# A change to a kernel

A Trainium2 kernel in raw Bass for eight cores. Each change is traced through the code before it is run; then its result is given, and at the end why.

## The inputs

From the reference program:

~~~python
D_MODEL = 1024
BATCH = 1
SEQ = 512
DEPTH = 1
CHUNK = 64
EPS = 1e-6
NEG_INF = -1e30
SSD_EXPAND = 2
D_SSD = SSD_EXPAND * D_MODEL
SSD_HEAD_DIM = 64
SSD_HEADS = D_SSD // SSD_HEAD_DIM
SSD_GROUPS = 4
SSD_STATE = 128
CONV_K = 4
CONV_DIM = D_SSD + 2 * SSD_GROUPS * SSD_STATE
ATTN_HEAD_DIM = 64
ATTN_HEADS = D_MODEL // ATTN_HEAD_DIM
ATTN_KV_HEADS = 4
ROPE_DIM = ATTN_HEAD_DIM // 4
ROPE_THETA = 500000.0
IDX_HEADS = 8
IDX_DIM = 64
DSA_MAX_TOPK = 256
QBLOCK = 128
IN_SIZES = (D_SSD, CONV_DIM, SSD_HEADS,
            ATTN_HEADS * ATTN_HEAD_DIM, ATTN_KV_HEADS * ATTN_HEAD_DIM, ATTN_KV_HEADS * ATTN_HEAD_DIM,
            IDX_HEADS * IDX_DIM, IDX_DIM, IDX_HEADS,
            D_MODEL, D_MODEL)
IN_DIM = sum(IN_SIZES)
PEER_HEADS = 8
PEER_TOPK = 16
N_KEYS = 128
N_EXPERTS = N_KEYS * N_KEYS
PEER_DKEY = 128
PEER_BLOCK = 128
kernel_name = "hybrid_ssd_dsa_peer_adaln_block"
~~~

The reference program's inputs, by name, type and shape, before any split over the cores:

~~~text
x: float32 [1, 512, 1024]
c: float32 [1, 1024]
positions: int32 [1, 512]
w_ada: float32 [1, 1024, 6144]
b_ada: float32 [1, 6144]
g_norm1: float32 [1, 1024]
g_norm2: float32 [1, 1024]
w_in: float32 [1, 1024, 9320]
conv_w: float32 [1, 4, 3072]
conv_b: float32 [1, 3072]
dt_bias: float32 [1, 32]
a_log: float32 [1, 32]
d_skip: float32 [1, 32]
g_ssd: float32 [1, 2048]
q_norm_g: float32 [1, 64]
k_norm_g: float32 [1, 64]
w_ssd_br: float32 [1, 2048, 1024]
w_attn_br: float32 [1, 1024, 1024]
w_out: float32 [1, 1024, 1024]
w_peer_q: float32 [1, 1024, 1024]
peer_subkeys: float32 [1, 8, 2, 128, 64]
peer_u: float32 [1, 16384, 1024]
peer_v: float32 [1, 16384, 1024]
~~~

## The kernel

This version passes the check below. Parts that the changes do not touch are left out, as marked.

~~~python
from contextlib import ExitStack
from itertools import islice
import numpy as np
import concourse.bass as bass
from concourse import mybir
P = 128
CORES = 8
T, D = 512, 1024
OWN = T // CORES
OWN0 = T - OWN
NT, NK = T // P, D // P
EPS = 1e-6
BIG = 1e30
SSD_H, SSD_P, SSD_G, SSD_N = 32, 64, 4, 128
D_SSD = SSD_H * SSD_P
NY = D_SSD // P
GH = SSD_H // SSD_G
NX = (D_SSD + 2 * SSD_G * SSD_N) // P
CONV_K = 4
AH, KVH, DH = 16, 4, 64
HH = AH // 2
IH = 8
# ... lines 23 to 30 left out
CW = 512
# ... lines 32 to 34 left out
THIRD = 2 * D
# ... lines 36 to 42 left out
OWN_PRODUCTS = ("z0", "z1", "gs", "ga")
# ... lines 44 to 48 left out
def unit_names():
    u = []
# ... lines 51 to 61 stand in the diff
    u += [("br_a", j) for j in range(8)] + [("br_s", j) for j in range(16)]
    u += [("out", 4 * n + j) for n, j in OUT_UNITS] + [("pq", j) for j in range(8)]
    return u
SIDE = [("br_a", 7), ("out", OUT_UNITS[0][1]), ("out", OUT_UNITS[1][1])]
ALL_UNITS = unit_names()
UNITS = [u for u in ALL_UNITS if u not in SIDE]
UNIT_AT = {n: i for i, n in enumerate(UNITS)}
VEC_ORDER = {u: i for i, u in enumerate(u for u in UNITS if u[0] == "ada0")}
ROW_ORDER = {u: i for i, u in enumerate(u for u in UNITS if u[0] == "row")}
SPLIT = {u: i for i, u in enumerate(u for u in UNITS if u[0] == "b" or u[0].startswith("xs"))}
KV_ORDER = {u: i for i, u in enumerate(u for u in UNITS if u[0] == "kv")}
PE_UNITS = [u for u in ALL_UNITS if u not in SPLIT and u not in VEC_ORDER and u not in ROW_ORDER and u not in KV_ORDER]
# ... lines 74 to 80 stand in the diff
    def __init__(self, eng, sem):
        self.eng, self.sem, self.n = eng, sem, 0
# ... lines 83 to 86 left out
    def wait(self, behind=0):
        if self.n > behind:
            self.eng.wait_ge(self.sem, self.n - behind)
def build(nc, A):
    F, R, U32, I32 = mybir.dt.float32, mybir.dt.float32r, mybir.dt.uint32, mybir.dt.int32
# ... lines 92 to 94 left out
    def at(name, shape, kb, dt=F):
        return nc.alloc_sbuf_tensor_at(name, shape, dt, offset=BASE + int(kb * KB))
    cpos = [64 * KB]
    def const(name, shape, dt=F):
        n = 4 * int(np.prod(shape[1:]))
        t = nc.alloc_sbuf_tensor_at(name, shape, dt, offset=BASE + cpos[0])
        cpos[0] += (n + 31) // 32 * 32
        assert cpos[0] <= 85 * KB, name
        return t
    hTh, hTl = at("hTh", [P, NK, T], 0, R), at("hTl", [P, NK, T], 16, R)
    ring = at("ring", [P, RING, UW], 32)
    ident, ones, tri, after = const("ident", [P, P]), const("ones", [P, P]), const("tri", [P, P]), const("after", [P, P])
    fold = const("fold", [P, P])
    eps = const("eps", [P, 1])
    iota16 = const("iota16", [P, PK])
    mod, cT = const("mod", [P, NK, 2]), const("cT", [P, NK])
    part, a1 = const("part", [P, 2, 2]), const("a1", [P, NK])
    pack = const("pack", [P, PACK_W])
    field = {n: pack[:, o:o + w] for n, o, w in PACK_AT}
# ... lines 114 to 123 stand in the diff
    side0 = nc.alloc_sbuf_tensor_at("side0", [P, UW], F, offset=BASE + cpos[0])
    dt, ad, w_small = const("dt", [P, NT, SSD_H]), const("ad", [P, NT, SSD_H]), const("w_small", [P, NK, NSMALL])
    sm = const("sm", [P, 96])
    xT = at("xT", [P, NK, T], 85)
    acc = at("acc", [P, 2, AC // 2], 133)
    cTz = at("cTz", [P, NK, 32], 143)
    xsq = at("xsq", [P, NK, T], 101)
    rms = at("rms", [P, 2, T], 149)
    xdec = at("xdec", [P, NT, CW], 85)
    btok = at("btok", [P, NT, SSD_G, SSD_N], 101)
# ... lines 134 to 140 stand in the diff
    st, xsk = at("st", [P, CW], 141), at("xsk", [P, CW], 143)
    mT = at("mT", [P, SSD_H, OWN], 149)
    kk = at("kk", [P, NT, KVH + 1, DH], 157)
    qq = at("qq", [P, HH + IH // 2, DH], 162)
    vt = at("vt", [P, NT, KVH * DH], 165)
# ... lines 146 to 155 left out
    ctok = at("ctok", [P, CW], 192)
    cacC = at("cacC", [P, SSD_G, OWN], 190)
# ... lines 158 to 160 left out
    hsq = at("hsq", [P, NT * KVH + HH, DH], 196)
    rot = at("rot", [P, 4, 32, ROT], 202)
    spl = at("spl", [P, 4, P], 141)
    rl = at("rl", [P, 4, T], 149)
    sco, work = at("sco", [P, T], 196), at("work", [P, T], 198)
# ... lines 166 to 172 stand in the diff
    x1, h2h, h2T = at("x1", [P, CW], 165), at("h2h", [P, CW], 167), at("h2T", [P, 4, P], 169)
    x1sq = at("x1sq", [P, CW], 171)
    subk = at("subk", [P, PH, NKEYS], 149)
    pq, pqT = at("pq", [P, CW], 171), at("pqT", [P, QH, P], 173)
# ... lines 177 to 190 left out
    rows = [at(f"row{i}", [P, D], kb) for i, kb in enumerate(row_kb)]
    NB, OVER_RING = len(row_kb), len(row_kb) - RING
    ctx = ExitStack()
    with ctx:
        bank = [ctx.enter_context(nc.psum_tensor(f"bank{i}", [P, 512], F)) for i in range(8)]
# ... lines 196 to 200 left out
        first_in, small_in = sem("first_in"), sem("small_in")
# ... lines 202 to 205 left out
        kv_hi, kv_lo = sem("kv_hi"), sem("kv_lo")
        late_in, row_mm, row_out, row_added = sem("late_in"), sem("row_mm"), sem("row_out"), sem("row_added")
        row_scaled, h_hi = sem("row_scaled"), sem("h_hi")
        h_lo, w_hi, w_lo = sem("h_lo"), sem("w_hi"), sem("w_lo")
        sq_done, sq_pair, ssq_done, mean_done = sem("sq_done"), sem("sq_pair"), sem("ssq_done"), sem("mean_done")
        root_done, h_ready = sem("root_done"), sem("h_ready")
        kv_done, kv_out, small_done, small_out = sem("kv_done"), sem("kv_out"), sem("small_done"), sem("small_out")
        qi_done, qi_out, q_done, q_out = sem("qi_done"), sem("qi_out"), sem("q_done"), sem("q_out")
        rope_arg, rope_done, k_ready, q_ready = sem("rope_arg"), sem("rope_done"), sem("k_ready"), sem("q_ready")
        sp_dve, sp_act, ad_done = sem("sp_dve"), sem("sp_act"), sem("ad_done")
        c_done, c_first, c_conv, c_ready = sem("c_done"), sem("c_first"), sem("c_conv"), sem("c_ready")
# ... lines 217 to 219 left out
        tp_done, tp_out = sem("tp_done"), sem("tp_out")
# ... lines 221 to 232 left out
        sc_done, sc_out = sem("sc_done"), sem("sc_out")
        idx_ready, side_in, gexp_done, dot_done = sem("idx_ready"), sem("side_in"), sem("gexp_done"), sem("dot_done")
# ... lines 235 to 241 stand in the diff
            product_done[name] = (own_done, b + 1)
        def unit(u):
            return side[SIDE.index(u)][:] if u in SIDE else ring[:, UNIT_AT[u] % RING]
        def wait_unit(eng, u):
            if u in SIDE:
                eng.wait_ge(side_in, 16 * len(SIDE))
                return
            i = UNIT_AT[u]
            eng.wait_ge(unit_in[i % RING], 16 * (i // RING + 1))
        def lo_hi(t, h):
            return t[64 * h:64 * h + 64]
        @block.sync
        def _(sp):
            sp.dma_start(cT[:], A["cT"]).then_inc(c_in, 16)
            def load(i):
                if i >= RING:
                    old = UNITS[i - RING]
                    if old in VEC_ORDER:
                        sp.wait_ge(ada_used, VEC_ORDER[old] + 1)
                    elif old in ROW_ORDER:
                        sp.wait_ge(row_added, ROW_ORDER[old] + 1)
                    elif old in KV_ORDER:
                        sp.wait_ge(kv_lo, KV_ORDER[old] + 1)
                    elif old in SPLIT:
                        sp.wait_ge(w_lo, SPLIT[old] + 1)
                    elif old in PE_ORDER:
                        sp.wait_ge(unit_used, PE_ORDER[old] + 1)
                    else:
                        sp.wait_ge(*product_done[old[0]])
                sp.dma_start(ring[:, i % RING], A["units"][i]).then_inc(unit_in[i % RING], 16)
            x3 = A["xT"].rearrange("p (k t) -> p k t", k=NK)
            for k in range(0, NK, 2):
                sp.dma_start(xT[:, k:k + 2], x3[:, k:k + 2]).then_inc(x_in[k // 2], 16)
# ... lines 275 to 299 stand in the diff
                    sp.wait_ge(cb_done, 1)
                    sp.wait_ge(w_done, 1)
                    for n, u in enumerate(SIDE):
                        sp.dma_start(side[n][:], A["side"][n]).then_inc(side_in, 16)
                if UNITS[i] == ("pq", 0):
                    sp.wait_ge(y_out, SSD_G)
                    sp.dma_start(subk[:], A["subkeys"].rearrange("p (h n) -> p h n", n=NKEYS)).then_inc(subk_in, 16)
                load(i)
            sp.wait_ge(out_made, 1)
            sp.dma_start(A["out"], outh[:]).then_inc(out_done, 16)
            sp.wait_ge(out_done, 16)
        @block.gpsimd
        def _(pool):
# ... lines 313 to 328 left out
            pool.sem_inc(consts_made, 1)
            def low_part(u):
                m = SPLIT[u]
                pool.wait_ge(w_hi, m + 1)
                pool.tensor_tensor(wlo[m % 2][:], unit(u), whi[:, m % 2].bitcast(F), ALU.subtract).then_inc(w_lo, 1)
            for u in UNITS:
                if u in SPLIT:
                    low_part(u)
                elif u in ROW_ORDER:
                    row, k = u[1] // NK, u[1] % NK
                    if k == 0:
# ... lines 340 to 344 left out
                        pool.tensor_scalar(ada[:], unit(u), cT[:, 0:1], 0.0, ALU.mult, ALU.add).then_inc(row_added, 1)
                    else:
                        pool.wait_ge(row_scaled, ROW_ORDER[u] - row)
                        pool.wait_ge(row_added, ROW_ORDER[u])
                        pool.tensor_tensor(ada[:], ada[:], unit(u), ALU.add).then_inc(row_added, 1)
# ... lines 350 to 365 left out
        def _(act):
            step = Steps(act, act_step)
            act.wait_ge(c_in, 16)
            act.activation(cT[:], cT[:], ACT.Silu).then_inc(cond_done, 1)
            for k in range(NK):
                if k % 2 == 0:
                    act.wait_ge(x_in[k // 2], 16)
                act.activation(xsq[:, k], xT[:, k], ACT.Square).then_inc(sq_done, 1)
# ... lines 374 to 376 left out
            act.activation(rms[:, 0], bank[7][:], ACT.Sqrt, scale=1.0 / D, bias=eps[:]).then_inc(root_done, 1)
            def high_part(u):
                m = SPLIT[u]
                wait_unit(act, u)
                if m >= 2:
                    act.wait_ge(tile_done, m - 1)
                elif m:
                    act.wait_ge(kv_done, NK // 2 - 1 + NT)
                else:
                    act.wait_ge(kv_done, NK // 2 - 1)
                act.activation(whi[:, m % 2], unit(u), ACT.Copy).then_inc(w_hi, 1)
            tile_unit = list(SPLIT)
            def kv_high(j):
                wait_unit(act, ("kv", j))
                if j >= 2:
                    act.wait_ge(kv_done, j - 1)
                act.activation(whi[:, j % 2], unit(("kv", j)), ACT.Copy).then_inc(kv_hi, 1)
            for n in range(NK // 2):
                act.wait_ge(ada_used, 4 * n + 4)
                act.activation(acc[:, n % 2], bank[5 + n % 2][:, 0:AC // 2], ACT.Copy).then_inc(ada_out, 1)
                act.wait_ge(mod_out, n + 1)
                for k in (2 * n, 2 * n + 1):
                    act.activation(xT[:, k], xT[:, k], ACT.Copy, scale=a1[:, k:k + 1]).then_inc(x_scaled, 1)
                if n == 0:
                    kv_high(0)
                for k in (2 * n, 2 * n + 1):
                    act.wait_ge(h_ready, k + 1)
                    act.activation(hTh[:, k], xT[:, k], ACT.Copy).then_inc(h_hi, 1)
# ... lines 405 to 444 stand in the diff
                if n >= 2:
                    act.wait_ge(silu_done, n - 1)
                act.activation(cacc[:, n % 2], bank[n % 2][:], ACT.Identity, scale=convw[:, m, 3:4],
                               bias=convb[:, m:m + 1]).then_inc(tile_first, 1)
                if 0 < n < len(tile_unit) - 2:
                    high_part(tile_unit[n + 2])
            def silu(n):
                act.wait_ge(conv_done, n + 1)
                if n >= 6:
                    act.wait_ge(xt_done, n - 5)
                act.activation(bT[:, n] if n < 4 else xsl[:, n % 2], cacc[:, n % 2], ACT.Silu).then_inc(silu_done, 1)
            tp_dst = [kT[:, 0], kT[:, 1], kiT[:], qT[:].rearrange("p j c -> p (j c)"), qiT[:].rearrange("p j c -> p (j c)")]
            tp_dst += [btok[:, k].rearrange("p g n -> p (g n)") for k in range(NT)]
            def tp_evac(n):
# ... lines 459 to 477 stand in the diff
                if j % NK:
                    wait_unit(act, ("row", j))
                    act.activation(unit(("row", j)), unit(("row", j)), ACT.Copy, scale=cT[:, j % NK:j % NK + 1]).then_inc(row_scaled, 1)
# ... lines 481 to 484 left out
            for h in range(2):
                act.activation(lo_hi(eacs, h), lo_hi(bank[3], h)[:, 96 + 16 * h:112 + 16 * h], ACT.Exp).then_inc(suf_exp, 1)
# ... lines 487 to 491 left out
            def state_copy(g):
# ... lines 493 to 495 left out
                act.activation(st[:], bank[5][:], ACT.Copy).then_inc(st_out, 1)
            def y_square(g):
# ... lines 498 to 501 left out
                act.activation(ysq[p0], y[p0, CW * (g % 2):CW * (g % 2) + CW], ACT.Square,
                               accum_out=sm[p0, 64 + g:65 + g]).then_inc(ysq_done, 1)
            def y_sqrt(g):
                p0 = slice(64 * (g // 2), 64 * (g // 2) + 64)
                act.wait_ge(ysq_done, g + 1)
                act.activation(sm[p0, 72 + g:73 + g], sm[p0, 64 + g:65 + g], ACT.Sqrt, scale=1.0 / CW, bias=eps[p0]).then_inc(root_done, 1)
            def y_transposed(g):
                act.wait_ge(yt_done, g + 1)
                act.activation(yT[:, 4 * g:4 * g + 4].rearrange("p j t -> p (j t)"), bank[6][:, 0:256], ACT.Copy).then_inc(yt_out, 1)
# ... lines 511 to 514 left out
            for t in range(NY):
                a = t - ATTN0
                if 0 <= a < HH:
# ... lines 518 to 520 left out
                    act.activation(pexp[:, a % 2], pm[:, a % 2], ACT.Exp, bias=sm[:, 16 + a:17 + a],
                                   accum_out=sm[:, 24 + a:25 + a]).then_inc(exp_done, 1)
                if a == HH + 1:
                    act.wait_ge(quarters_done, 1)
                    act.activation(attnT[:].rearrange("p j c -> p (j c)"), bank[4][:], ACT.Copy).then_inc(quarters_out, 1)
# ... lines 526 to 589 left out
            for s in range(SLOTS):
# ... lines 591 to 594 left out
                act.activation(place[:, s % 8], fold[:, 0:OWN], ACT.Copy, scale=coef[:, s:s + 1]).then_inc(placed, 1)
        @block.vector
        def _(dve):
            step = Steps(dve, dve_step)
            def do(ins):
                step(ins)
                step.wait()
            def normalise(k):
                step(dve.tensor_tensor(xT[:, k], xT[:, k], rms[:, 1], ALU.mult))
            def kv_low(j):
                dve.wait_ge(kv_hi, j + 1)
                dve.tensor_tensor(wlo[j % 2][:], unit(("kv", j)), whi[:, j % 2].bitcast(F), ALU.subtract).then_inc(kv_lo, 1)
            def h_tiles(n):
# ... lines 608 to 613 left out
                dve.sem_inc(mod_out, 1)
                for k in (2 * n, 2 * n + 1):
                    dve.wait_ge(x_scaled, k + 1)
                    dve.scalar_tensor_tensor(xT[:, k], mask[:], mod[:, k, 0:1], xT[:, k], ALU.mult, ALU.add).then_inc(h_ready, 1)
                if n == 0:
                    kv_low(0)
                for k in (2 * n, 2 * n + 1):
                    dve.wait_ge(h_hi, k + 1)
                    dve.tensor_tensor(hTl[:, k], xT[:, k], hTh[:, k].bitcast(F), ALU.subtract).then_inc(h_lo, 1)
            do(dve.memset(cTz[:], 0.0))
            dve.wait_ge(cond_done, 1)
            dve.tensor_copy(cTz[:, :, 0:1], cT[:].unsqueeze(2)).then_inc(cond_done, 1)
            for k in range(0, NK, 2):
                dve.wait_ge(sq_done, k + 2)
                dve.tensor_tensor(xsq[:, k], xsq[:, k], xsq[:, k + 1], ALU.add).then_inc(sq_pair, 1)
            dve.wait_ge(root_done, 1)
# ... lines 630 to 636 stand in the diff
                    normalise(2 * n + 2)
                    normalise(2 * n + 3)
                    kv_low(n + 1)
            do(dve.tensor_copy(posf[:], posi[:]))
# ... lines 641 to 655 left out
            dve.sem_inc(rope_arg, 2)
            NKH = NT * KVH
            def head_norm(blocks, c0, n, gain):
                for x3, c in blocks:
                    m = x3.shape[1]
                    step(dve.tensor_tensor(hsq[:, c:c + m], x3, x3, ALU.mult))
                step.wait()
                do(dve.tensor_reduce(sm[:, c0:c0 + n], hsq[:, c0:c0 + n], AX.X, ALU.add))
                do(dve.tensor_scalar(sm[:, c0:c0 + n], sm[:, c0:c0 + n], 1.0 / DH, EPS, ALU.mult, ALU.add))
                dve.sem_inc(mean_done, 1)
                dve.wait_ge(root_done, 2 if c0 == 0 else 3)
                do(dve.reciprocal(sm[:, c0:c0 + n], sm[:, 32 + c0:32 + c0 + n]))
                for x3, c in blocks:
                    m = x3.shape[1]
                    step(dve.tensor_tensor(x3, x3, sm[:, c:c + m].unsqueeze(2).to_broadcast([P, m, DH]), ALU.mult))
                step.wait()
                for x3, c in blocks:
                    step(dve.tensor_tensor(x3, x3, gain[:].unsqueeze(1).to_broadcast([P, x3.shape[1], DH]), ALU.mult))
                step.wait()
            def rope(blocks):
                for x3, t, r0 in blocks:
                    n = x3.shape[1]
                    cs, sn = (tab[:, t].unsqueeze(1).to_broadcast([P, n, ROT]) for tab in (cosT, sinT))
                    t1, t2 = x3[:, :, 0:ROT], x3[:, :, ROT:2 * ROT]
                    for k, (x, tab) in enumerate(((t1, cs), (t2, sn), (t2, cs), (t1, sn))):
                        step(dve.tensor_tensor(rot[:, k, r0:r0 + n], x, tab, ALU.mult))
                step.wait()
                for x3, t, r0 in blocks:
                    n = x3.shape[1]
                    step(dve.tensor_tensor(x3[:, :, 0:ROT], rot[:, 0, r0:r0 + n], rot[:, 1, r0:r0 + n], ALU.subtract))
                    step(dve.tensor_tensor(x3[:, :, ROT:2 * ROT], rot[:, 2, r0:r0 + n], rot[:, 3, r0:r0 + n], ALU.add))
                step.wait()
            dve.wait_ge(kv_out, 2 * NT)
            head_norm([(kk[:, t, 0:KVH], KVH * t) for t in range(NT)], 0, NKH, kg)
            dve.wait_ge(rope_done, 2)
            dve.wait_ge(small_out, 2)
            rope([(kk[:, t], t, (KVH + 1) * t) for t in range(NT)])
            dve.sem_inc(k_ready, 1)
# ... lines 694 to 701 left out
            dve.sem_inc(sp_dve, 1)
# ... lines 703 to 710 left out
            do(dve.scalar_tensor_tensor(ad[:], dt[:], -1.0, alog[:].unsqueeze(1).to_broadcast([P, NT, SSD_H]), ALU.mult, ALU.mult))
            step(dve.tensor_copy(adz[:, 0:NT - 1], ad[:, 0:NT - 1]))
            do(dve.tensor_copy(adz[0:64, NT - 1], ad[0:64, NT - 1]))
# ... lines 714 to 734 stand in the diff
                for k in range(1, CONV_K):
                    ins = dve.scalar_tensor_tensor(cacc[:, n % 2, k:], bank[n % 2][:, 0:T - k], convw[:, m, 3 - k:4 - k],
                                                   cacc[:, n % 2, k:], ALU.mult, ALU.add)
                    if k < CONV_K - 1:
                        do(ins)
                    else:
                        ins.then_inc(conv_done, 1)
            def index_scores():
# ... lines 743 to 749 left out
                dve.sem_inc(ixs_done, 1)
            def index_mask():
                dve.wait_ge(fold_done, 1)
                do(dve.tensor_tensor(sco[:], bank[6][:], mask[:], ALU.mult))
                dve.sem_inc(ixm_done, 1)
# ... lines 755 to 762 left out
            def select():
# ... lines 764 to 770 left out
                do(dve.tensor_scalar(eqm[:], mask[:], -1.0, BIG, ALU.add, ALU.mult))
                do(dve.tensor_tensor(mb[:], mb[:], eqm[:], ALU.min))
            def mod_row(row, b, n):
# ... lines 774 to 781 stand in the diff
            conv(3)
# ... lines 783 to 788 left out
            dve.sem_inc(w_done, 1)
            def own_pairs():
# ... lines 791 to 793 left out
                for g in range(SSD_G):
                    dve.wait_ge(seg_exp, g + 1)
                    m8 = mT[64:128, GH * g:GH * g + GH]
                    dve.tensor_tensor(m8, m8, cbm[64:128, g].unsqueeze(1).to_broadcast([64, GH, OWN]), ALU.mult).then_inc(m_done, 1)
            def state_in(n):
# ... lines 799 to 812 left out
                dve.sem_inc(xt_out, 1)
# ... lines 814 to 816 left out
            def y_in(g):
                p0, c, _ = group(g)
# ... lines 819 to 823 left out
                dve.sem_inc(y_out, 1)
                dve.wait_ge(own_out, q + 1)
                dve.tensor_tensor(y[p0, c], y[p0, c], z[p0, c], ALU.mult).then_inc(yz_done, 1)
            def y_norm(g):
                p0, c, (ss, ms, rt, rs) = group(g)
                dve.wait_ge(root_done, g + 4)
# ... lines 830 to 959 left out
        def _(pe):
# ... lines 961 to 970 left out
            def free(name, j, ins):
                ins.then_inc(product_done[name][0] if LAST[name] == (name, j) else unit_used, 1)
            def pair(name, j, units, lhs, b, width=CW):
                wait_unit(pe, (name, j))
                n = UW // (2 * width)
                w = unit((name, j)).rearrange("p (k h c) -> p k h c", k=n, h=2)
                for a in range(n):
                    k = n * (j % units) + a
                    for h in range(2):
                        ins = pe.matmul(lo_hi(b, h)[:, 0:width], lhs(k), w[:, a, h], start=(k == 0), stop=(k == n * units - 1))
                free(name, j, ins)
            own = lambda k: xT[:, k, OWN0:T]
            def ada_unit(n, i):
                wait_unit(pe, ("ada0", 4 * n + i))
                w = unit(("ada0", 4 * n + i)).rearrange("p (f k c) -> p f k c", f=2, k=2)
                for f in range(2):
# ... lines 987 to 990 left out
            def ada_group(n):
                if n >= 2:
                    pe.wait_ge(mod_out, n - 1)
                for i in range(4):
                    ada_unit(n, i)
            def mod_cols(n):
                pe.wait_ge(ada_out, n + 1)
# ... lines 998 to 1027 stand in the diff
                pair("qi", j, 4, own, bank[5], 256)
            pe.wait_ge(small_in, 16)
            for t in range(NT):
                for k in range(NK):
                    ins = pe.matmul(bank[4][:, 96 * t:96 * t + 96], xT[:, k, t * P:(t + 1) * P], w_small[:, k, 0:96],
                                    start=(k == 0), stop=(k == NK - 1))
            for h in range(2):
                for k in range(NK):
# ... lines 1036 to 1052 stand in the diff
                if n == 0:
                    pe.wait_ge(h_lo, NK)
                pe.wait_ge(w_lo, n + 1)
                hi, lo = (w.rearrange("p (k c) -> p k c", k=NK) for w in (whi[:, n % 2], wlo[n % 2][:]))
                for k in range(NK):
                    for i, (w, a) in enumerate(((hi, hTh), (hi, hTl), (lo, hTh))):
                        ins = pe.matmul(bank[n % 2][:], w[:, k], a[:, k], start=(k == 0 and i == 0), stop=(k == NK - 1 and i == 2))
                ins.then_inc(tile_done, 1)
            def prep_t(n):
                o = bank[TP_BANK[n]]
                if n == 2:
                    for t in range(NT):
                        for e in range(2):
                            ins = pe.matmul(lo_hi(o, e)[:, t * P:(t + 1) * P], kk[:, t, KVH], ident[:], start=True, stop=True)
                elif n < 5:
                    for i in range((4, 4, 0, 4, 2)[n]):
                        src = kk[:, i, 2 * n:2 * n + 2] if n < 2 else qq[:, 2 * i:2 * i + 2] if n == 3 else qq[:, HH + 2 * i:HH + 2 * i + 2]
                        ins = pe.transpose(o[:, i * P:(i + 1) * P], src.rearrange("p h d -> p (h d)"), ident[:])
                else:
                    pe.wait_ge(seg_exp, n - 4)
                    for g in range(SSD_G):
# ... lines 1074 to 1105 stand in the diff
                          start=(u == 0), stop=(u == NT - 1))
            for h in range(2):
                ins = pe.matmul(lo_hi(bank[3], h)[:, 0:P], tri[64:128, 64:128], ad[64:128].rearrange("p t h -> p (t h)"),
# ... lines 1109 to 1124 left out
            def state(g):
# ... lines 1126 to 1128 left out
                else:
                    pe.wait_ge(tp_out, 9)
# ... lines 1131 to 1154 left out
            def scores(n):
                if n:
                    pe.wait_ge(pt_out, n)
                else:
                    pe.wait_ge(tp_out, 9)
# ... lines 1160 to 1168 left out
            def values(n):
                pe.wait_ge(pt_out, n + 1)
                e, j = n % 2, n // 2
                for h in range(2):
                    o = lo_hi(bank[7], h)[:, (4 * e + j) * DH:(4 * e + j + 1) * DH]
                    kv = 2 * h + e
# ... lines 1175 to 1184 left out
            for t in range(NY):
# ... lines 1186 to 1204 left out
                    x_t(t - 1)
                if t >= 7 and t % 4 == 3:
                    y_t((t - 7) // 4)
                if t and t % 4 == 0:
                    pe.wait_ge(own_out, t // 4)
                if t == 0:
                    pe.wait_ge(h_hi, NK + 1)
                for j in (2 * (t % 4), 2 * (t % 4) + 1):
                    pair(OWN_PRODUCTS[t // 4], j, 8, lambda k: own_h[:, k], bank[3])
                if t in ROW_TILES:
                    if t == ROW_TILES[0]:
                        pe.wait_ge(tp_out, 9)
                    else:
                        pe.wait_ge(yt_out, t // 4 - 1)
                    mod_row(ROW_TILES.index(t), 6)
                if 0 <= a < HH:
# ... lines 1221 to 1257 left out
            pe.matmul(bank[3][:, 0:1], fold[:], sm[:, 81:82], start=False, stop=True).then_inc(ss2_done, 1)
# ... lines 1259 to 1309 left out
def lay_out(inp):
    a = {k: np.asarray(v) for k, v in inp.items()}
    col = lambda v: np.ascontiguousarray(v.reshape(-1, P).T)
# ... lines 1313 to 1315 left out
    def tiles(w):
        return [w[:, P * j:P * j + P].reshape(NK, P, P).transpose(1, 0, 2).reshape(P, UW) for j in range(4)]
    def pair(lo, hi):
        width = lo.shape[1]
        n = UW // (2 * width)
        w = np.stack([lo, hi], axis=1)
        return [w[n * P * j:n * P * (j + 1)].reshape(n, P, 2, width).transpose(1, 0, 2, 3).reshape(P, UW)
                for j in range(w.shape[0] // (n * P))]
# ... lines 1324 to 1329 left out
    parts = {"kv": block(cols(C_K)), "qi": halves(cols(C_QI)), "q": halves(wq), "c": block(cols(C_C)), "b": tiles(cols(C_B)),
             "gs": halves(cols(C_G, D)), "ga": halves(cols(C_G + D, D)), "br_s": halves(a["w_ssd_br"][0]),
             "br_a": halves(a["w_attn_br"][0]), "out": [u for i in range(2) for u in pair(*(a["w_out"][0][:, c + 256 * i:c + 256 * i + 256] for c in (0, CW)))]}
# ... lines 1333 to 1336 left out
    for i in range(2):
        parts[f"z{i}"] = pair(cols(C_Z + CW * i), cols(C_Z + D + CW * i))
    w_ada = a["w_ada"][0]
    first = w_ada[:, :THIRD].reshape(4, 2, P, 2, NK // 2, 2, P).transpose(4, 0, 2, 1, 5, 3, 6)
# ... lines 1341 to 1354 stand in the diff
        "U": a["peer_u"][0], "V": a["peer_v"][0],
    }
    shared = {k: np.ascontiguousarray(v) for k, v in shared.items()}
    x, pos = a["x"][0], a["positions"][0]
    maps = []
    for c in range(CORES):
        n = OWN * (c + 1)
        window = np.zeros((T, D), x.dtype)
        window[T - n:] = x[:n]
        at = np.zeros(T, pos.dtype)
        at[T - n:] = pos[:n]
        inside = np.zeros((1, T), np.float32)
# ... lines 1367 to 1376 stand in the diff
    from concourse.bass_utils import run_bass_kernel_spmd
    maps = lay_out(inputs)
    nc = bacc.Bacc("TRN2", target_bir_lowering=False, num_devices=CORES)
    aps = {n: nc.dram_tensor(n, v.shape, mybir.dt.from_np(v.dtype), kind="ExternalInput").ap() for n, v in maps[0].items()}
# ... lines 1381 to 1385 left out
~~~

## The check

Each version is built for the chip and then run in the instruction-level simulator with its race detector on. The run must end, and the outputs must be finite and agree with the reference within bounds. A version can fail by a data race, a semaphore race, a deadlock, NaN or inf, wrong values, a read of memory that it has not written, or a refusal by the build. The simulator fills memory that was never written with NaN and refuses most reads of bytes that still belong to an earlier tile.

## Change 1, to the kernel above

~~~diff
--- before.py
+++ after.py
@@ -51,11 +51,9 @@
     for k in range(NK // 2):
         u += [("kv", k)] * (k > 0) + [("ada0", 4 * k + i) for i in range(4)] + [("kv", k)] * (k == 0)
     rows = iter([("row", j) for j in range(4 * NK)])
-    u += [("qi", j) for j in range(4)]
-    u += [("q", j) for j in range(8)] + [("c", j) for j in range(4)]
     tiles = iter([("b", j) for j in range(4)] + [(f"xs{b}", j) for b in range(SSD_G) for j in range(4)])
-    u += [next(tiles), next(tiles)]
-    u += [next(tiles), next(tiles), next(tiles), next(rows), next(tiles), next(rows)]
+    u += [("qi", j) for j in range(4)] + [next(tiles)] + [("q", j) for j in range(4)] + [next(tiles)] + [("q", j) for j in range(4, 8)]
+    u += [("c", 0), ("c", 1), next(tiles), ("c", 2), ("c", 3), next(tiles), next(tiles), next(rows), next(tiles), next(rows)]
     for t in range(NY):
         own = OWN_PRODUCTS[t // 4]
         u += list(islice(tiles, 1)) + [(own, 2 * (t % 4)), (own, 2 * (t % 4) + 1)] + list(islice(rows, 2))
@@ -74,7 +72,7 @@
 LAST = {u[0]: u for u in PE_UNITS}
 PE_ORDER = {u: i for i, u in enumerate(u for u in PE_UNITS if LAST[u[0]] != u)}
 PACK = (("b_ada", 2 * NK), ("g1", NK), ("conv_w", NX * CONV_K), ("conv_b", NX), ("dt_bias", SSD_H), ("a_log", SSD_H),
-        ("d_skip", SSD_H), ("q_g", DH), ("k_g", DH), ("mask_t", NT), ("pos", NT + 1))
+        ("d_skip", SSD_H), ("q_g", DH), ("k_g", DH), ("mask_t", NT), ("pos", NT + 1), ("mask", T))
 PACK_AT = [(n, sum(w for _, w in PACK[:i]), w) for i, (n, w) in enumerate(PACK)]
 PACK_W = sum(w for _, w in PACK)
 class Steps:
@@ -114,10 +112,10 @@
     bada, g1 = field["b_ada"].rearrange("p (k i) -> p k i", i=2), field["g1"]
     convw, convb = field["conv_w"].rearrange("p (m k) -> p m k", k=CONV_K), field["conv_b"]
     dtb, alog, dskip, qg, kg = (field[n] for n in ("dt_bias", "a_log", "d_skip", "q_g", "k_g"))
-    maskt, posi = field["mask_t"], field["pos"].bitcast(I32)
+    maskt, mask, posi = field["mask_t"], field["mask"], field["pos"].bitcast(I32)
     gssd = const("gssd", [P, D_SSD // 2])
     posf = const("posf", [P, NT + 1])
-    mask, own_h = const("mask", [P, T]), const("own_h", [P, NK, OWN])
+    own_h = const("own_h", [P, NK, OWN])
     cosT, sinT = const("cosT", [P, NT + 1, ROT]), const("sinT", [P, NT + 1, ROT])
     wS, eacs = const("wS", [P, NT, SSD_H]), const("eacs", [P, SSD_H // 2])
     wi = const("wi", [P, IH // 2])
@@ -134,7 +132,8 @@
     bT = at("bT", [P, SSD_G, T], 109)
     cacc, xsl = at("cacc", [P, 2, T], 93), at("xsl", [P, 2, T], 97)
     yT = at("yT", [P, NY, OWN], 125)
-    gt1, sh2 = at("gt1", [P, CW], 129), at("sh2", [P, CW], 131)
+    rows1 = at("rows1", [P, 2, CW], 129)
+    gt1, sh2 = rows1[:, 0], rows1[:, 1]
     whi = at("whi", [P, 2, UW], 117, R)
     wlo = [at("wlo0", [P, UW], 137, R), at("wlo1", [P, UW], 145, R)]
     ada = at("ada", [P, UW], 133)
@@ -166,7 +165,8 @@
     selm, eqm, cum = at("selm", [P, T], 200), at("eqm", [P, T], 202), at("cum", [P, T], 204)
     pm, pexp, pts = at("pm", [P, 2, T], 196), at("pexp", [P, 2, T], 200), at("pts", [P, 2, NT, P], 109)
     ytmp, ysq = at("ytmp", [P, CW], 204), at("ysq", [P, CW], 204)
-    sc2, gt2, g2, xh = (at(n, [P, CW], 157 + 2 * i) for i, n in enumerate(("sc2", "gt2", "g2", "xh")))
+    rows2 = at("rows2", [P, 4, CW], 157)
+    sc2, gt2, g2, xh = (rows2[:, i] for i in range(4))
     attnT = at("attnT", [P, 4, P], 194)
     side = [at("side1", [P, UW], 175), side0, at("side2", [P, UW], 113)]
     mg, mgt, mgT = at("mg", [P, CW], 173), at("mgt", [P, CW], 175), at("mgT", [P, 4, P], 178)
@@ -235,7 +235,7 @@
         gelu_done, coef_done = sem("gelu_done"), sem("coef_done")
         placed, row_used, out_made, out_done = sem("placed"), sem("row_used"), sem("out_made"), sem("out_done")
         block = ctx.enter_context(nc.Block())
-        N_FIRST, N_LATE = 2, 13
+        N_LATE = 3
         product_done = {"qi": (qi_done, 1), "q": (q_done, 1), "c": (c_done, 1),
                         "br_s": (brs_done, 1), "br_a": (bra_done, 1), "out": (o_done, 1)}
         for b, name in enumerate(OWN_PRODUCTS):
@@ -275,25 +275,16 @@
             for i in range(4):
                 load(i)
             sp.dma_start(pack[:], A["pack"]).then_inc(first_in, 16)
-            sp.dma_start(mask[:], A["mask"].partition_broadcast(P)).then_inc(first_in, 16)
-            early = UNIT_AT["kv", 3] + 1
+            early = UNIT_AT["ada0", 2 * NK - 1] + 1
             for i in range(4, early):
                 load(i)
             sp.dma_start(w_small[:], A["w_small"].rearrange("p (k c) -> p k c", k=NK)).then_inc(small_in, 16)
-            def half_rows(t, n, r, done):
-                for h in range(2):
-                    sp.dma_start(lo_hi(t, h), A[n][2 * r + h:2 * r + h + 1, :].partition_broadcast(64)).then_inc(done, 16)
             for i in range(early, len(UNITS)):
-                if UNITS[i] == ("c", 0):
-                    half_rows(gssd, "g_ssd", 0, late_in)
-                    half_rows(gt1, "b_rows", 0, late_in)
-                    half_rows(sh2, "b_rows", 1, late_in)
-                if UNITS[i] == ("xs1", 1):
+                if UNITS[i] == ("z0", 0):
                     sp.wait_ge(tp_out, 5)
-                    half_rows(sc2, "b_rows", 2, late_in)
-                    half_rows(gt2, "b_rows", 3, late_in)
-                    half_rows(g2, "g2", 0, late_in)
-                    sp.dma_start(xh[:], A["xh"]).then_inc(late_in, 16)
+                    sp.dma_start(gssd[:], A["g_ssd"]).then_inc(late_in, 16)
+                    sp.dma_start(rows1[:], A["rows1"].rearrange("p (r c) -> p r c", r=2)).then_inc(late_in, 16)
+                    sp.dma_start(rows2[:], A["rows2"].rearrange("p (r c) -> p r c", r=4)).then_inc(late_in, 16)
                 if UNITS[i] == ("xs2", 0):
                     sp.wait_ge(tp_out, 9)
                     sp.wait_ge(ix_done, 4)
@@ -405,40 +396,29 @@
                 if n + 1 < NK // 2:
                     kv_high(n + 1)
             act.activation(own_h[:], xT[:, :, OWN0:], ACT.Copy).then_inc(h_hi, 1)
-            act.wait_ge(rope_arg, 2)
-            act.activation(cosT[:], cosT[:], ACT.Sin).then_inc(rope_done, 1)
-            act.activation(sinT[:], sinT[:], ACT.Sin).then_inc(rope_done, 1)
+            high_part(tile_unit[0])
             for t in range(NT):
                 act.wait_ge(kv_done, NK // 2 + t)
                 act.activation(kk[:, t, 0:KVH].rearrange("p h d -> p (h d)"), bank[t][:, 0:256], ACT.Copy).then_inc(kv_out, 1)
                 act.activation(vt[:, t], bank[t][:, 256:512], ACT.Copy).then_inc(kv_out, 1)
+            high_part(tile_unit[1])
+            act.wait_ge(rope_arg, 2)
+            act.activation(cosT[:], cosT[:], ACT.Sin).then_inc(rope_done, 1)
+            act.activation(sinT[:], sinT[:], ACT.Sin).then_inc(rope_done, 1)
+            act.wait_ge(qi_done, 1)
+            act.activation(qq[:, HH:].rearrange("p h d -> p (h d)"), bank[5][:, 0:256], ACT.Copy).then_inc(qi_out, 1)
+            act.wait_ge(mean_done, 1)
+            act.activation(sm[:, 32:48], sm[:, 0:16], ACT.Sqrt).then_inc(root_done, 1)
             sm4 = bank[4][:, 0:NT * 96].rearrange("p (t c) -> p t c", t=NT)
             act.wait_ge(small_done, 1)
+            act.activation(kk[:, :, KVH], sm4[:, :, SSD_H:96], ACT.Copy).then_inc(small_out, 1)
             act.activation(dt[:], sm4[:, :, 0:SSD_H], ACT.Copy).then_inc(small_out, 1)
-            act.activation(kk[:, :, KVH], sm4[:, :, SSD_H:96], ACT.Copy).then_inc(small_out, 1)
-            act.wait_ge(mean_done, 1)
-            act.activation(sm[:, 32:48], sm[:, 0:16], ACT.Sqrt).then_inc(root_done, 1)
-            act.wait_ge(qi_done, 1)
-            act.activation(qq[:, HH:].rearrange("p h d -> p (h d)"), bank[5][:, 0:256], ACT.Copy).then_inc(qi_out, 1)
             act.activation(wi[:], bank[5][:, 256:260], ACT.Copy, scale=float(IH ** -0.5)).then_inc(qi_out, 1)
             act.wait_ge(sp_dve, 1)
             act.activation(spl[:, 0], spl[:, 1], ACT.Exp, scale=-1.0).then_inc(sp_act, 1)
             act.activation(alog[:], alog[:], ACT.Exp).then_inc(sp_act, 1)
             act.wait_ge(sp_dve, 2)
             act.activation(spl[:, 2], spl[:, 2], ACT.Ln).then_inc(sp_act, 1)
-            act.wait_ge(q_done, 1)
-            act.activation(qq[:, 0:HH].rearrange("p h d -> p (h d)"), bank[6][:], ACT.Copy).then_inc(q_out, 1)
-            act.wait_ge(c_done, 1)
-            act.activation(ctok[:], bank[1][:], ACT.Copy).then_inc(c_first, 1)
-            act.wait_ge(mean_done, 2)
-            act.activation(sm[:, 48:56], sm[:, 16:24], ACT.Sqrt).then_inc(root_done, 1)
-            high_part(tile_unit[0])
-            high_part(tile_unit[1])
-            act.wait_ge(c_done, 2)
-            for f in range(SSD_G):
-                m = NX - SSD_G + f
-                act.activation(cacC[:, f], bank[7][:, f * P + 64:f * P + P], ACT.Identity, scale=convw[:, m, 3:4],
-                               bias=convb[:, m:m + 1]).then_inc(c_first, 1)
             def first_tap(n):
                 m = NY + n if n < 4 else n - 4
                 act.wait_ge(tile_done, n + 1)
@@ -459,19 +439,32 @@
                 act.wait_ge(tp_done, n + 1)
                 w = 256 if n == 4 else 512
                 act.activation(tp_dst[n], bank[TP_BANK[n]][:, 0:w], ACT.Copy).then_inc(tp_out, 1)
+            first_tap(0)
+            high_part(tile_unit[2])
             for n in range(3):
                 tp_evac(n)
+            act.wait_ge(q_done, 1)
+            act.activation(qq[:, 0:HH].rearrange("p h d -> p (h d)"), bank[6][:], ACT.Copy).then_inc(q_out, 1)
+            act.wait_ge(mean_done, 2)
+            act.activation(sm[:, 48:56], sm[:, 16:24], ACT.Sqrt).then_inc(root_done, 1)
+            first_tap(1)
+            act.wait_ge(c_done, 1)
+            act.activation(ctok[:], bank[3][:], ACT.Copy).then_inc(c_first, 1)
+            tp_evac(3)
+            tp_evac(4)
+            act.wait_ge(c_done, 2)
+            for f in range(SSD_G):
+                m = NX - SSD_G + f
+                act.activation(cacC[:, f], bank[7][:, f * P + 64:f * P + P], ACT.Identity, scale=convw[:, m, 3:4],
+                               bias=convb[:, m:m + 1]).then_inc(c_first, 1)
+            silu(0)
+            silu(1)
             act.wait_ge(c_conv, SSD_G)
             act.activation(cC[:], cacC[:], ACT.Silu).then_inc(c_ready, 1)
-            first_tap(0)
-            tp_evac(3)
-            tp_evac(4)
-            high_part(tile_unit[2])
-            silu(0)
             for n in range(4):
                 act.wait_ge(ix_done, n + 1)
                 act.activation(rl[:, n], bank[2 + n][:], ACT.Relu, scale=DH ** -0.5).then_inc(rl_done, 1)
-            for n in range(1, 4):
+            for n in range(2, 4):
                 first_tap(n)
                 silu(n)
             def scaled_row(j):
@@ -630,7 +623,7 @@
             do(dve.reciprocal(rms[:, 1], rms[:, 0]))
             normalise(0)
             normalise(1)
-            dve.wait_ge(first_in, 16 * N_FIRST)
+            dve.wait_ge(first_in, 16)
             for n in range(NK // 2):
                 h_tiles(n)
                 if n + 1 < NK // 2:
@@ -714,21 +707,6 @@
             dve.sem_inc(ad_done, 1)
             dve.tensor_tensor(rr[64:128], tri[64:128, 64:128].unsqueeze(1).to_broadcast([64, SSD_H, OWN]),
                               ad[64:128, 3].unsqueeze(2).to_broadcast([64, SSD_H, OWN]), ALU.mult).then_inc(ad_done, 1)
-            dve.wait_ge(q_out, 1)
-            head_norm([(qq[:, 0:HH], NKH)], NKH, HH, qg)
-            dve.wait_ge(qi_out, 2)
-            rope([(qq[:], NT, (KVH + 1) * NT)])
-            dve.sem_inc(q_ready, 1)
-            for f in range(SSD_G):
-                m = NX - SSD_G + f
-                dve.wait_ge(c_first, 1 + SSD_G)
-                for k in range(1, CONV_K):
-                    ins = dve.scalar_tensor_tensor(cacC[:, f], bank[7][:, f * P + 64 - k:f * P + P - k],
-                                                   convw[:, m, 3 - k:4 - k], cacC[:, f], ALU.mult, ALU.add)
-                    if k < CONV_K - 1:
-                        do(ins)
-                    else:
-                        ins.then_inc(c_conv, 1)
             def conv(n):
                 m = NY + n if n < 4 else n - 4
                 dve.wait_ge(tile_first, n + 1)
@@ -774,8 +752,23 @@
                 dve.wait_ge(row_mm, n)
                 dve.tensor_tensor(row[:], bank[b][:], row[:], ALU.add).then_inc(row_out, 1)
             conv(0)
+            dve.wait_ge(q_out, 1)
+            head_norm([(qq[:, 0:HH], NKH)], NKH, HH, qg)
+            dve.wait_ge(qi_out, 2)
+            rope([(qq[:], NT, (KVH + 1) * NT)])
+            dve.sem_inc(q_ready, 1)
+            conv(1)
+            for f in range(SSD_G):
+                m = NX - SSD_G + f
+                dve.wait_ge(c_first, 1 + SSD_G)
+                for k in range(1, CONV_K):
+                    ins = dve.scalar_tensor_tensor(cacC[:, f], bank[7][:, f * P + 64 - k:f * P + P - k],
+                                                   convw[:, m, 3 - k:4 - k], cacC[:, f], ALU.mult, ALU.add)
+                    if k < CONV_K - 1:
+                        do(ins)
+                    else:
+                        ins.then_inc(c_conv, 1)
             index_scores()
-            conv(1)
             conv(2)
             index_mask()
             top_rounds(0, 2)
@@ -998,30 +991,39 @@
                 for i in range(2):
                     ins = pe.transpose(bank[5 + n % 2][:, AC // 2 + i * P:AC // 2 + i * P + P], acc[:, n % 2, i * P:i * P + P], ident[:])
                 ins.then_inc(mod_mm, 1)
-            def kv(k, ts):
+            def kv(k, passes):
                 j = k // 2
                 hi, lo = (w.rearrange("p (k c) -> p k c", k=2)[:, k % 2] for w in (whi[:, j % 2], wlo[j % 2][:]))
-                pe.wait_ge(h_lo, k + 1)
-                pe.wait_ge(kv_lo, j + 1)
-                for t in ts:
-                    c = slice(t * P, t * P + P)
-                    for i, (a, w) in enumerate(((hTh, hi), (hTh, lo), (hTl, hi))):
-                        ins = pe.matmul(bank[t][:], a[:, k, c], w, start=(k == 0 and i == 0), stop=(k == NK - 1 and i == 2))
-                    if k == NK - 1:
-                        ins.then_inc(kv_done, 1)
+                pe.wait_ge(kv_hi, j + 1)
+                pe.wait_ge(h_hi, k + 1)
+                for i in passes:
+                    a, w = ((hTh, hi), (hTh, lo), (hTl, hi))[i]
+                    if i == 2:
+                        pe.wait_ge(h_lo, k + 1)
+                    elif i == 1:
+                        pe.wait_ge(kv_lo, j + 1)
+                    for t in range(NT):
+                        ins = pe.matmul(bank[t][:], a[:, k, t * P:(t + 1) * P], w, start=(k == 0 and i == 0), stop=(k == NK - 1 and i == 2))
+                        if k == NK - 1 and i == 2:
+                            ins.then_inc(kv_done, 1)
                 return ins
             pe.wait_ge(cond_done, 2)
             ada_group(0)
             mod_cols(0)
-            for n in range(NK // 2):
-                kv(2 * n, range(NT))
+            kv(0, range(3))
+            ada_group(1)
+            kv(1, (0,))
+            mod_cols(1)
+            kv(1, (1, 2)).then_inc(kv_done, 1)
+            for n in range(1, NK // 2):
                 if n + 1 < NK // 2:
                     ada_group(n + 1)
-                ins = kv(2 * n + 1, (0, 1))
+                kv(2 * n, (0,))
                 if n + 1 < NK // 2:
                     mod_cols(n + 1)
-                ins = kv(2 * n + 1, (2, 3))
-                if n < NK // 2 - 1:
+                kv(2 * n, (1, 2))
+                ins = kv(2 * n + 1, range(3))
+                if n + 1 < NK // 2:
                     ins.then_inc(kv_done, 1)
             pe.wait_ge(mod_out, NK // 2)
             for j in range(4):
@@ -1036,17 +1038,6 @@
                     ins = pe.matmul(lo_hi(bank[5], h)[:, 256:260], own(k), w_small[:, k, 96 + 4 * h:100 + 4 * h],
                                     start=(k == 0), stop=(k == NK - 1))
             ins.then_inc(small_done, 1)
-            for j in range(8):
-                pair("q", j, 8, own, bank[6])
-            pe.wait_ge(root_done, 1)
-            pe.wait_ge(kv_out, 4)
-            for j in range(NK // 2):
-                wait_unit(pe, ("c", j))
-                w = unit(("c", j)).rearrange("p (k c) -> p k c", k=2)
-                for a in range(2):
-                    k = 2 * j + a
-                    ins = pe.matmul(bank[1][:], xT[:, k, T - P:T], w[:, a], start=(k == 0), stop=(k == NK - 1))
-                free("c", j, ins)
             def tile(n):
                 if n >= 2:
                     pe.wait_ge(conv_done, n - 1)
@@ -1074,32 +1065,43 @@
                         ins = pe.transpose(o[:, g * P:(g + 1) * P], bT[:, g, (n - 5) * P:(n - 4) * P], ident[:])
                 ins.then_inc(tp_done, 1)
             pe.wait_ge(kv_out, 2 * NT)
+            tile(0)
             pe.wait_ge(small_out, 2)
             pe.wait_ge(k_ready, 1)
             for n in range(3):
                 prep_t(n)
+            for j in range(8):
+                pair("q", j, 8, own, bank[6])
+            tile(1)
+            pe.wait_ge(tp_out, 2)
+            for j in range(NK // 2):
+                wait_unit(pe, ("c", j))
+                w = unit(("c", j)).rearrange("p (k c) -> p k c", k=2)
+                for a in range(2):
+                    k = 2 * j + a
+                    ins = pe.matmul(bank[3][:], xT[:, k, T - P:T], w[:, a], start=(k == 0), stop=(k == NK - 1))
+                free("c", j, ins)
+            pe.wait_ge(q_ready, 1)
+            pe.wait_ge(qi_out, 2)
+            prep_t(3)
+            prep_t(4)
+            pe.wait_ge(root_done, 1)
             pe.wait_ge(c_first, 1)
             for f in range(SSD_G):
                 ins = pe.transpose(bank[7][:, f * P:(f + 1) * P], ctok[:, f * P:(f + 1) * P], ident[:])
             ins.then_inc(c_done, 1)
-            tile(0)
-            pe.wait_ge(q_ready, 1)
-            pe.wait_ge(qi_out, 2)
-            prep_t(3)
-            prep_t(4)
+            tile(2)
             pe.wait_ge(tp_out, 5)
             for n in range(4):
                 e = slice(64 * (n % 2), 64 * (n % 2) + 64)
                 for h in range(2):
                     ins = pe.matmul(lo_hi(bank[2 + n], h), qiT[e, n // 2, 64 * h:64 * h + 64], kiT[e], start=True, stop=True)
                 ins.then_inc(ix_done, 1)
-            tile(1)
+            tile(3)
             pe.wait_ge(c_conv, SSD_G)
             pe.wait_ge(rl_done, 4)
-            tile(2)
             pe.wait_ge(ixs_done, 1)
             pe.matmul(bank[6][:], fold[:], sco[:], start=True, stop=True).then_inc(fold_done, 1)
-            tile(3)
             pe.wait_ge(ad_done, 1)
             for u in range(NT):
                 pe.matmul(bank[2][:, 0:P], (ones if u else after)[:], adz[:, u:u + NT].rearrange("p t h -> p (t h)"),
@@ -1341,14 +1343,15 @@
     parts["ada0"] = [first[n, i].reshape(P, UW) for n in range(NK // 2) for i in range(4)]
     parts["row"] = [w_ada[P * k:P * k + P, THIRD + UW * i:THIRD + UW * i + UW] for i in range(4) for k in range(NK)]
     small = np.concatenate([cols(C_DT, SSD_H), cols(C_KI, DH), cols(C_WI, IH)], axis=1)
+    by_half = lambda v: np.repeat(v.reshape(2, -1), OWN, axis=0)
+    b_rows = a["b_ada"][0, THIRD:].reshape(4, D)
     wide = lambda v: np.broadcast_to(v.reshape(1, -1), (P, v.size))
     packed = {
         "b_ada": a["b_ada"][0, :THIRD].reshape(2, NK, P).transpose(2, 1, 0).reshape(P, 2 * NK), "g1": col(a["g_norm1"][0]),
         "conv_w": a["conv_w"][0].reshape(CONV_K, NX, P).transpose(2, 1, 0).reshape(P, NX * CONV_K), "conv_b": col(a["conv_b"][0]),
         "dt_bias": wide(a["dt_bias"]), "a_log": wide(a["a_log"]), "d_skip": wide(a["d_skip"]), "q_g": wide(a["q_norm_g"]), "k_g": wide(a["k_norm_g"])}
     shared = {
-        "cT": col(a["c"][0]), "b_rows": a["b_ada"][0, THIRD:].reshape(8, CW), "g2": a["g_norm2"].reshape(2, CW),
-        "g_ssd": a["g_ssd"].reshape(2, D_SSD // 2),
+        "cT": col(a["c"][0]), "g_ssd": by_half(a["g_ssd"]), "rows1": np.concatenate([by_half(b_rows[i]) for i in (0, 1)], axis=1),
         "w_small": small.reshape(NK, P, NSMALL).transpose(1, 0, 2).reshape(P, NK * NSMALL),
         "units": np.stack([parts[n][j] for n, j in UNITS]), "side": np.stack([parts[n][j] for n, j in SIDE]),
         "subkeys": a["peer_subkeys"][0].transpose(1, 3, 0, 2).reshape(P, PH * NKEYS),
@@ -1367,10 +1370,10 @@
         inside[:, T - n:] = 1
         own = np.concatenate([at[OWN0:], at[OWN0:]])
         half = x[n - OWN:n].reshape(OWN, 2, CW).transpose(1, 0, 2).reshape(P, CW)
-        maps.append({**shared, "xh": np.ascontiguousarray(half), "xT": np.ascontiguousarray(window.T.reshape(NK, P, T).transpose(1, 0, 2).reshape(P, NK * T)),
-                     "pack": np.ascontiguousarray(np.concatenate([packed[n] if n in packed else col(inside[0]) if n == "mask_t" else
-                                                                  np.concatenate([col(at), own[:, None]], axis=1).view(np.float32) for n, _ in PACK], axis=1)),
-                     "mask": inside})
+        late = np.concatenate([by_half(b_rows[2]), by_half(b_rows[3]), by_half(a["g_norm2"]), half], axis=1)
+        maps.append({**shared, "rows2": np.ascontiguousarray(late), "xT": np.ascontiguousarray(window.T.reshape(NK, P, T).transpose(1, 0, 2).reshape(P, NK * T)),
+                     "pack": np.ascontiguousarray(np.concatenate([packed[n] if n in packed else col(inside[0]) if n == "mask_t" else wide(inside) if n == "mask" else
+                                                                  np.concatenate([col(at), own[:, None]], axis=1).view(np.float32) for n, _ in PACK], axis=1))})
     return maps
 def kernel(**inputs):
     import concourse.bacc as bacc
~~~

### Trace

1. Hunks in order.
- Units: `b0`..`b3` are interleaved among the `q` and `c` units.
- `PACK` gains `mask`; `mask` becomes a view of `pack`, and only `own_h` remains of the old const pair.
- `gt1`/`sh2` become views of `rows1` (129 KB). `sc2, gt2, g2, xh` become views of `rows2` (157 KB).
- `N_FIRST` goes and `N_LATE` becomes 3.
- SP: one `pack` load, new `early`, and three late loads at `("z0", 0)`.
- ACT: `high_part(0)`/`(1)` move up. The `bank[5]` copy moves ahead of the `small_done` wait. `first_tap(0)`/`(1)` move ahead of the `q`/`c` evacuations. `c` now comes from `bank[3]`.
- DVE: `first_in` is 16; the q head norm and the c conv move behind `conv(0)` and `conv(1)`.
- PE: `kv` runs in passes, `tile(0)` comes before `q`, `tile(1)` before `c`, and `tile(2)`/`tile(3)` move.
- Host: packed layouts to match.

2. Ring order. k=0 gives ada0..3, kv0; the later k give kv, then four ada. That makes 20 units. Then qi are 20-23, b0 24, q0-3 25-28, b1 29, q4-7 30-33, c0 34, c1 35, b2 36, c2 37, c3 38, b3 39, xs0_0 40. `ring` at 32 KB with 4 KB units ends where consts begin at 64 KB, so eight slots fit (the definition of `RING` is left out). Load 29 needs unit 21 (qi1) released, which PE does before `tile(0)`. Load 36 (b2) needs unit 28 (q3). Does ACT's `high_part(tile_unit[2])` block the `q` products? PE reaches `q` needing `k_ready`, `small_out` 2 and `kv_out`, all given earlier, so q3 is released and b2 arrives. Load 39 needs q5, likewise free.

3. `kv_done` count. `kv(1, (1, 2)).then_inc` gives 1, n=1 gives 2, n=2 gives 3. For n=3 only the last k with i=2 increments, once per t, giving 7. `high_part(0)` waits for 3, so j=2, the last user of slot 0, is done. `high_part(1)` waits for 3+4=7, so j=3 is done with slot 1. The pool's `low_part` waits `w_hi`, which follows those. The slots are sound.

4. kv passes. Pass 0 waits `kv_hi` and `h_hi`, pass 1 `kv_lo`, pass 2 `h_lo`. `start` holds only at k=0, i=0 and `stop` only at k=7, i=2, once per bank. Each of the four banks is opened once.

5. Cross-engine waits after `tile(0)`. DVE: `conv(0)`, then `q_out`, `q_ready`, `conv(1)`, then `c_first` 5. ACT: `first_tap(0)`, three evacuations, q copy, `first_tap(1)`, `c_done` 1, evacuations 3 and 4, `c_done` 2, then silu. PE: `tile(1)`, `tp_out` 2, `c`, `q_ready`, prep 3 and 4, transposes, `tile(2)` needing `conv_done` 1. Each wait has an earlier producer, so no cycle shows.

6. SP waits `tp_out` 5 before unit z0_0 (45). Everything the first five evacuations need is at index 38 or lower, so SP is not part of a cycle. Three DMAs match `N_LATE = 3` in number; the waits on `late_in` are left out.

7. `bank[5]`. PE writes the `qi` products to `bank[5]` columns 0:256, and `qi_done` reaches 1 at the last one. PE then issues the 32 matmuls into `bank[4]`, and after them `bank[5], h)[:, 256:260]`, with only `small_in` awaited. On ACT the order is now `act.wait_ge(qi_done, 1)`, the copy of `bank[5][:, 0:256]`, and only afterwards `act.wait_ge(small_done, 1)`. Does anything hold PE's writes until that copy is over? PE waits for `qi_out` only before `prep_t(3)`. Does anything hold ACT's copy until those writes end? `kv_done` and `rope_arg` do not depend on them. Previously the `small_done` wait stood ahead of this read, and it covered the `wi` matmuls because the increment sits on the last of them. Now a PE write and an ACT read of one bank are unordered. The columns are disjoint, but the Trainium skill's page on PSUM says that two engines on the same bank and quadrant collide even at disjoint columns. This is a fault in ordering, whether or not timing keeps the accesses apart.

8. Space under the early `first_tap`. `xT = at("xT", [P, NK, T], 85)` is 8·512·4 = 16384 bytes, 85 to 101 KB, 2 KB per k. `cacc` is at 93, [P, 2, 512], 4 KB. So `cacc[:, 0]` occupies 93-95, which is `xT[:, 4]`, and `cacc[:, 1]` occupies 95-97, which is `xT[:, 5]`. Who still reads xT? `own = lambda k: xT[:, k, OWN0:T]` feeds `pair("q", j, 8, own, bank[6])`, and the `c` products read `xT[:, k, T - P:T]`.

9. Order of those accesses. ACT `first_tap(0)` waits only `tile_done` 1 and writes all 512 columns of `cacc[:, 0]`. On PE, `tile(0)` is now ahead of `q`. After it PE awaits `small_out` 2 (given on ACT before `first_tap(0)`) and `k_ready` (DVE, before `conv(0)`), then the three `prep_t`; no printed wait puts the q reads before or after the tap. PE reads `xT[:, 4, 448:512]` in the q products while ACT, and then DVE's `conv(0)`, write columns 448:512 of the same bytes. `q` does not read `own_h`, the separate copy, so nothing saves it. Formerly all `q` and `c` products preceded `tile(0)` on PE, and `tile_done` covered them.

10. The `c` products come after `tp_out` 2, whose evacuations follow `first_tap(0)` on ACT's FIFO queue, so xT k=4 is already convolution data by then. `first_tap(1)` waits `tile_done` 2 and writes `xT[:, 5]` beside the `c` reads. Wrong values would follow from this even on a lucky schedule.

11. `bT` at 109 and `wlo1` at 145 do not touch xT. `pack` holds the mask in place of the old const, so space does not grow. Host `wide(inside)` gives (128, 512), equal to the view's width.

12. Weighing. No deadlock or build refusal shows. Two unordered pairs do: PE `wi` writes against ACT's read of `bank[5]`, and ACT/DVE writes of `cacc` against PE's reads of `xT`. The second also spoils `q` and `c`, but the race comes before any comparison of outputs. The forecast is a data race.

Verdict before the run: it fails with a data race (chance of passing: 3 in 100).

### Result

The version failed with a data race.

~~~text
PsumBankConflict: PSUM bank conflict (core 0): PE WRITE(bank5) and the earlier Activation READ(bank5) both use PSUM bank 5, partitions 0-31, and nothing orders them: the earlier instruction is Activation instruction #49 and engine PE is only synchronized with Activation instructions through #35.
Prior Instruction I-1271 : ACT Activation wait:S[qi_done]>=1 out=[dt.float32@qq_97_set+512:[[768, 128], [1, 256]]] in=[dt.float32@bank5_set:[[512, 128], [1, 256]], 0, 1, 0] func=ActivationFunctionType.Copy  update:S[qi_out]++1
Current Instruction I-3314 :  PE Matmult out=[dt.float32@bank5_set+256:[[512, 64], [1, 4]]] in=[dt.float32@w_small_75_set+96:[[832, 128], [1, 4]], dt.float32@xT_77_set+448:[[4096, 128], [1, 64]]] start_tensor_calc=True stop_tensor_calc=False tile_size=(128, 64) tile_position=(0, 0) 
~~~

## Trying a fix

Step 7 found this fault: instruction #49 is the copy of `bank[5][:, 0:256]` into `qq`, and the PE write at `bank5_set+256` is a `wi` matmul. `small_done` must cover that read again. Steps 8 and 9 name the `cacc` and `xT` overlap, which needs other space for tiles 0 and 1.

~~~diff
--- before.py
+++ after.py
@@ -135,4 +135,5 @@
     rows1 = at("rows1", [P, 2, CW], 129)
     gt1, sh2 = rows1[:, 0], rows1[:, 1]
+    conv_acc = lambda n: rows1 if n < 2 else cacc
     whi = at("whi", [P, 2, UW], 117, R)
     wlo = [at("wlo0", [P, UW], 137, R), at("wlo1", [P, UW], 145, R)]
@@ -284,4 +285,5 @@
                     sp.wait_ge(tp_out, 5)
                     sp.dma_start(gssd[:], A["g_ssd"]).then_inc(late_in, 16)
+                    sp.wait_ge(silu_done, 2)
                     sp.dma_start(rows1[:], A["rows1"].rearrange("p (r c) -> p r c", r=2)).then_inc(late_in, 16)
                     sp.dma_start(rows2[:], A["rows2"].rearrange("p (r c) -> p r c", r=4)).then_inc(late_in, 16)
@@ -407,9 +409,9 @@
             act.activation(sinT[:], sinT[:], ACT.Sin).then_inc(rope_done, 1)
             act.wait_ge(qi_done, 1)
+            act.wait_ge(small_done, 1)
             act.activation(qq[:, HH:].rearrange("p h d -> p (h d)"), bank[5][:, 0:256], ACT.Copy).then_inc(qi_out, 1)
             act.wait_ge(mean_done, 1)
             act.activation(sm[:, 32:48], sm[:, 0:16], ACT.Sqrt).then_inc(root_done, 1)
             sm4 = bank[4][:, 0:NT * 96].rearrange("p (t c) -> p t c", t=NT)
-            act.wait_ge(small_done, 1)
             act.activation(kk[:, :, KVH], sm4[:, :, SSD_H:96], ACT.Copy).then_inc(small_out, 1)
             act.activation(dt[:], sm4[:, :, 0:SSD_H], ACT.Copy).then_inc(small_out, 1)
@@ -425,5 +427,5 @@
                 if n >= 2:
                     act.wait_ge(silu_done, n - 1)
-                act.activation(cacc[:, n % 2], bank[n % 2][:], ACT.Identity, scale=convw[:, m, 3:4],
+                act.activation(conv_acc(n)[:, n % 2], bank[n % 2][:], ACT.Identity, scale=convw[:, m, 3:4],
                                bias=convb[:, m:m + 1]).then_inc(tile_first, 1)
                 if 0 < n < len(tile_unit) - 2:
@@ -433,5 +435,5 @@
                 if n >= 6:
                     act.wait_ge(xt_done, n - 5)
-                act.activation(bT[:, n] if n < 4 else xsl[:, n % 2], cacc[:, n % 2], ACT.Silu).then_inc(silu_done, 1)
+                act.activation(bT[:, n] if n < 4 else xsl[:, n % 2], conv_acc(n)[:, n % 2], ACT.Silu).then_inc(silu_done, 1)
             tp_dst = [kT[:, 0], kT[:, 1], kiT[:], qT[:].rearrange("p j c -> p (j c)"), qiT[:].rearrange("p j c -> p (j c)")]
             tp_dst += [btok[:, k].rearrange("p g n -> p (g n)") for k in range(NT)]
@@ -712,6 +714,6 @@
                 dve.wait_ge(tile_first, n + 1)
                 for k in range(1, CONV_K):
-                    ins = dve.scalar_tensor_tensor(cacc[:, n % 2, k:], bank[n % 2][:, 0:T - k], convw[:, m, 3 - k:4 - k],
-                                                   cacc[:, n % 2, k:], ALU.mult, ALU.add)
+                    ins = dve.scalar_tensor_tensor(conv_acc(n)[:, n % 2, k:], bank[n % 2][:, 0:T - k], convw[:, m, 3 - k:4 - k],
+                                                   conv_acc(n)[:, n % 2, k:], ALU.mult, ALU.add)
                     if k < CONV_K - 1:
                         do(ins)
~~~

`small_done` puts the last `bank[5]` write before the copy. `rows1`, 4 KB at 129, holds tiles 0 and 1 before its late load, which now waits for both silus; their units have indices below 45, so no cycle shows. Tiles 2 and 3 reach `cacc` after the `c` products through `tile_done`. The remaining risk is a hazard in the reordered code through left-out bank numbers or tensor addresses; passing is more likely than not. Chance of passing: 77 in 100.

The patched version passed the check.

The run confirms that the patched version has no reported race and right outputs; it was not run on a chip. The patch cures the `bank[5]` fault, and the `cacc` overlap by the code, though no run tested that hunk alone. The copy into `qq` can no longer overlap the small products, and SP holds `rows1` and all later loads until two silus. PE could instead await `qi_out` before the `wi` matmuls.

## Why change 1 failed

The deciding rule is in the message: both engines use one bank and quadrant and nothing orders them; by the Trainium skill's page on PSUM, two engines in one bank and quadrant at the same time collide whatever the columns. Before the change the `small_done` wait stood ahead of the copy on ACT, so PE's writes were over before the read.

That page measured error 1004 and wrong data for reads that overlap a TensorE write, so a chip would be harmed when the two overlap. Whether the timing on a chip makes them overlap was not tried.

The trace in hindsight. The forecast was right, and step 7 decided it.

Step 6 is false in "is at index 38 or lower". `first_tap(1)` calls `high_part(tile_unit[3])`, which is b3 at index 39, and it stands before `tp_evac(3)` and `tp_evac(4)`. Since 39 is still below z0_0 at 45, no cycle follows.

The second fault, in steps 8 to 10, is borne out by the code, but no message names it. The patched version lacks it, as tiles 0 and 1 use the space of `rows1`. Step 2 took RING as 8 from the layout, and step 6 left the `late_in` waits open.

To carry over. When a PSUM evacuation is moved ahead of a semaphore wait, list every write to that bank, and every read of it by another engine, in the quadrants that are read, which the wait covered, other columns included. When products move behind work that reuses SBUF by address, recompute whether their operands still stand.
